# A change to a kernel

A Trainium2 kernel in Tile. Each change is traced through the code before it is run; then its result is given, and at the end why.

## The inputs

From the reference program:

~~~python
D_MODEL = 2048
BATCH = 1
SEQ = 512
DEPTH = 2
DEC_BATCH = 8
DEC_SEQ = 16
PAST_LEN = 256
CHUNK = 64
N_A = DEPTH // 2
N_B = DEPTH - N_A
EXPAND_A = 2
E_A = EXPAND_A * D_MODEL
POOL_WINDOWS = (2, 4, 8, 16)
N_POOL_GROUPS = len(POOL_WINDOWS)
G_A = E_A // N_POOL_GROUPS
POOL_PAD = max(POOL_WINDOWS) - 1
N_HEADS = 16
HEAD_DIM = D_MODEL // N_HEADS
W_B = N_HEADS * HEAD_DIM
Q_BLOCK = 128
EPS = 1e-6
F_BIAS_MEAN = 3.0
kernel_name = 'yoco_pool_fox_streaming_step'
_drawn_inputs = setup_inputs
def setup_inputs(seed: int = 0) -> dict:
    key = jax.random.key(seed)
    ks = jax.random.split(key, 20)
    f32 = jnp.float32
    nrm = lambda k, s: jax.random.normal(k, s, f32)
    return {
        'x_prompt': nrm(ks[0], (BATCH, SEQ, D_MODEL)),
        'x_sample': nrm(ks[1], (DEC_BATCH, DEC_SEQ, D_MODEL)),
        'cache_k': nrm(ks[2], (DEC_BATCH, PAST_LEN, N_HEADS, HEAD_DIM)),
        'cache_v': nrm(ks[3], (DEC_BATCH, PAST_LEN, N_HEADS, HEAD_DIM)),
        'cache_logf': jax.nn.log_sigmoid(F_BIAS_MEAN + nrm(ks[4], (DEC_BATCH, PAST_LEN, N_HEADS))),
        'state_pool': nrm(ks[5], (N_A, DEC_BATCH, POOL_PAD, E_A)),
        'norm_a': 1.0 + 0.02 * nrm(ks[6], (N_A, D_MODEL)),
        'w_in_a': nrm(ks[7], (N_A, D_MODEL, 2 * E_A)) * D_MODEL ** -0.5,
        'w_grp_a': nrm(ks[8], (N_A, N_POOL_GROUPS, G_A, G_A)) * G_A ** -0.5,
        'scale_a': 1.0 + 0.02 * nrm(ks[9], (N_A, E_A)),
        'w_out_a': nrm(ks[10], (N_A, E_A, D_MODEL)) * E_A ** -0.5,
        'norm_kv': 1.0 + 0.02 * nrm(ks[11], (D_MODEL,)),
        'w_kv': nrm(ks[12], (D_MODEL, 2 * W_B + N_HEADS)) * D_MODEL ** -0.5,
        'b_f': F_BIAS_MEAN + 0.1 * nrm(ks[13], (N_HEADS,)),
        'norm_b': 1.0 + 0.02 * nrm(ks[14], (N_B, D_MODEL)),
        'w_in_b': nrm(ks[15], (N_B, D_MODEL, 2 * W_B)) * D_MODEL ** -0.5,
        'w_out_b': nrm(ks[16], (N_B, W_B, D_MODEL)) * W_B ** -0.5,
        'norm_f': 1.0 + 0.02 * nrm(ks[17], (D_MODEL,)),
    }
def setup_inputs(seed=0):
    import zlib
    import numpy as np
    out = dict(_drawn_inputs(seed))
    spreads = {}
    factors = {'cache_logf': 8.6,
     'norm_a': 2.772,
     'scale_a': 5.918,
     'norm_kv': 2.903,
     'norm_b': 8.0,
     'norm_f': 7.971}
    for name, (base, spread) in spreads.items():
        noise = np.random.default_rng([zlib.crc32(name.encode()), seed]).standard_normal(out[name].shape)
        drawn = base * np.exp(spread * noise) if base else spread * noise
        out[name] = __import__('jax').numpy.asarray(drawn.astype(out[name].dtype))
    for name, factor in factors.items():
        out[name] = (out[name] * factor).astype(out[name].dtype)
    return out
~~~

## The kernel

This version passes the check below. Parts that the changes do not touch are left out, as marked.

~~~python
import numpy as np
from contextlib import ExitStack
import concourse.bass as bass
import concourse.tile as tile
from concourse import mybir
from concourse._compat import with_exitstack
from concourse.masks import make_identity
F32 = mybir.dt.float32
F32R = mybir.dt.float32r
AF = mybir.ActivationFunctionType
ALU = mybir.AluOpType
AX = mybir.AxisListType
PSUM = bass.MemoryType.PSUM
DRAM = bass.MemoryType.DRAM
P = 128
D = 2048
KT = D // P
NP = 512
NB = 8
NI = 16
NS = NB * NI
NT = NP + NS
TT = NT // P
HALF = NT // 2
E_A = 4096
G_A = 1024
PAST = 256
H = 16
PAD = 15
EPS = 1e-6
NEG = -1.0e30
SEG = PAD + NI
UW = PAD + NP + NB * SEG
@with_exitstack
def tile_yoco_step(ctx, tc, i, o):
    nc = tc.nc
    dma = nc.sync.dma_start
    store = nc.sync.dma_start
    const = ctx.enter_context(tc.tile_pool(name="const", bufs=1))
    big = ctx.enter_context(tc.tile_pool(name="big", bufs=1))
    wp = ctx.enter_context(tc.tile_pool(name="wp", bufs=1))
    dram = ctx.enter_context(tc.tile_pool(name="dram", bufs=1, space=DRAM))
    def csel(t, view, pattern, op, fill, base, cm):
        nc.gpsimd.affine_select(out=view, in_=view, pattern=pattern, compare_op=op, fill=fill, base=base,
                                channel_multiplier=cm)
    def newton_rsqrt(pool, v, r, shape, tag):
        a = pool.tile(shape, F32, tag=tag, name=tag)
        nc.scalar.activation(a, v, AF.Sqrt)
        nc.vector.reciprocal(r, a)
        nc.vector.tensor_tensor(a, r, r, op=ALU.mult)
        nc.vector.tensor_tensor(a, a, v, op=ALU.mult)
        nc.vector.tensor_scalar(a, a, -0.5, 1.5, op0=ALU.mult, op1=ALU.add)
# ... lines 53 to 60 stand in the diff
    cols = const.tile([P, 80], F32, name="cols")
    na_c, sc_c, nkv_c, nb_c = cols[:, 0:16], cols[:, 16:48], cols[:, 48:64], cols[:, 64:80]
    R = const.tile([P, NT], F32, name="R")
    ps = ctx.enter_context(tc.tile_pool(name="ps", bufs=1, space=PSUM))
    def split(hi, lo, x):
        nc.scalar.activation(hi, x, AF.Copy)
        nc.vector.tensor_tensor(lo, x, hi.bitcast(F32), op=ALU.subtract)
    def wchunk(src, nk, nn, scale=None):
        raw = wp.tile([P, nk, nn], F32, tag="raw", name="raw", bufs=4)
        dma(raw, src)
        if scale is not None:
            nc.vector.tensor_tensor(raw, raw, scale.unsqueeze(2).to_broadcast([P, nk, nn]), op=ALU.mult)
        hi = wp.tile([P, nk, nn], F32R, tag="whi", name="whi", bufs=3)
        lo = wp.tile([P, nk, nn], F32R, tag="wlo", name="wlo", bufs=3)
        split(hi, lo, raw)
        return hi, lo
    def mm3(acc_, wh, wl, xh, xl, first, last):
# ... lines 78 to 89 stand in the diff
    woutb = i["w_out_b"][0].rearrange("(kt p) n -> p kt n", p=P)
    wout = i["w_out_a"][0].rearrange("(kt p) n -> p kt n", p=P)
# ... lines 92 to 97 stand in the diff
            count[0] += 1
            if count[0] % 3 == 0:
                return psa.tile([P, 2, 512], F32, tag="mmx", name="mmx")
            return ps.tile([P, 2, 512], F32, tag="mm", name="mm", bufs=2)
        def load_rows(names, c0):
            rows = pa.tile([96, P], F32, tag="s0", name="rows")
            r0 = 0
            for nm in names:
                v = i[nm] if len(i[nm].shape) == 1 else i[nm][0]
                n = v.shape[0] // P
                dma(rows[r0 : r0 + n, :], v.rearrange("(r c) -> r c", c=P))
                r0 += n
            pc = tbank()
            transpose(pc[:, :r0], rows[:r0, :], r0)
            nc.vector.tensor_copy(cols[:, c0 : c0 + r0], pc[:, :r0])
        xq = [pa.tile([P, 4, TT, 256], F32, tag=t, name="xq") for t in ("dh", "dl")]
        ssq = pa.tile([P, TT, 2], F32, tag="mh", name="ssq", bufs=2)
        def load_eighth(e):
            x = xq[e // 4][:, e % 4]
            cs = slice(e * 256, (e + 1) * 256)
            dma(x[:, 4, :], i["x_sample"].rearrange("b s d -> (b s) d")[:, cs])
# ... lines 119 to 148 stand in the diff
            rs = pa.tile([P, TT], F32, tag="s1", name="rs")
            newton_rsqrt(pa, v, rs, [P, TT], "nr")
            for t in range(TT):
                dg = pa.tile([P, P], F32, tag="us", name="dg")
                nc.vector.tensor_scalar_mul(dg, ident, rs[:, t : t + 1])
# ... lines 154 to 164 stand in the diff
                        kk = 2 * c + k
# ... lines 166 to 195 stand in the diff
                    e0 = 2 * sh - 1
                    nc.vector.tensor_tensor(nx[:, e0:], cur[:, e0:], cur[:, e0 - sh : UW - sh], op=ALU.add)
                    cur, sh = nx, sh * 2
                dd = pa.tile([P, NT], F32, tag="tmp", name="dd")
                nc.vector.tensor_tensor(dd[:, : w - 1], cur[:, PAD : PAD + w - 1], inv[:, : w - 1], op=ALU.mult)
                nc.vector.tensor_tensor(dd[:, : w - 1], dd[:, : w - 1], ub[:, PAD : PAD + w - 1], op=ALU.subtract)
                nc.vector.scalar_tensor_tensor(dd[:, w - 1 : NP], cur[:, PAD + w - 1 : PAD + NP], 1.0 / w,
                                               ub[:, PAD + w - 1 : PAD + NP], op0=ALU.mult, op1=ALU.subtract)
                cseg = cur[:, PAD + NP :].rearrange("p (b s) -> p b s", s=SEG)
# ... lines 205 to 223 stand in the diff
            sg = pa.tile([P, 2, NT], F32, tag="sg", name="sg")
            for b in range(2):
                nc.vector.tensor_tensor(halves(sg[:, b, :]), pp[b][:, :, :HALF], halves(R), op=ALU.mult)
                nc.scalar.activation(sg[:, b, :], sg[:, b, :], AF.Silu)
            return sg
        def y_pair(g, p, sg):
            wg = i["w_grp_a"][0, g].rearrange("(kt p) n -> p kt n", p=P)
            pp = gemm_pair(wg[:, :, p * 2 * P : (p + 1) * 2 * P], 8, lambda k: (d8[0][:, k, :], d8[1][:, k, :]))
            mh = pa.tile([P, 2, NT], F32R, tag="mh", name="mh", bufs=2)
            ml = pa.tile([P, 2, NT], F32R, tag="ml", name="ml", bufs=2)
            for b in range(2):
                t = sg[:, b, :]
                e = g * 8 + p * 2 + b
                nc.vector.scalar_tensor_tensor(halves(t), pp[b][:, :, :HALF], sc_c[:, e : e + 1], halves(t), op0=ALU.mult,
                                               op1=ALU.mult)
                split(mh[:, b, :], ml[:, b, :], t)
            return mh, ml
        def out_pairs(g, p, m, after=None):
            k0 = g * 8 + p * 2
            for c in range(8):
                pp = gemm_pair(wout[:, k0 : k0 + 4, c * 2 * P : (c + 1) * 2 * P], 4,
                               lambda k: (m[k // 2][0][:, k % 2, :], m[k // 2][1][:, k % 2, :]))
                for b in range(2):
                    a = halves(acc[:, 2 * c + b, :])
                    nc.vector.tensor_tensor(a, pp[b][:, :, :HALF], a, op=ALU.add)
# ... lines 249 to 266 stand in the diff
            m = []
            for p in range(4):
                sg = gate_pair(g, p)
                if p == 2:
                    out_pairs(g, 0, m)
                    m = []
                m.append(y_pair(g, p, sg))
            pend = (g, 2, m)
        xh = big.tile([P, KT, NT], F32R, tag="xh", name="xh2")
        xl = big.tile([P, KT, NT], F32R, tag="xl", name="xl2")
        sq = pa.tile([P, NT], F32, tag="s0", name="sq")
        def after(k):
            split(xh[:, k, :], xl[:, k, :], acc[:, k, :])
            s = pa.tile([P, NT], F32, tag="tmp", name="sqk")
            if k == 0:
                nc.scalar.activation(sq, acc[:, k, :], AF.Square)
            else:
                nc.scalar.activation(s, acc[:, k, :], AF.Square)
# ... lines 285 to 296 stand in the diff
        psb = ctx2.enter_context(tc.tile_pool(name="psb", bufs=1, space=PSUM))
        Fq = pb.tile([P, 4, H], F32, name="Fq")
        FqS = pb.tile([P, 2, H], F32, name="FqS")
# ... lines 300 to 325 stand in the diff
                transpose(a[:, j * P : (j + 1) * P], t[:, j * P : (j + 1) * P])
            nc.scalar.activation(n[:, :4, :].rearrange("p t d -> p (t d)"), a, AF.Copy)
            yield
            b = tbank()
            transpose(b[:, :P], t[:, NP:NT])
# ... lines 331 to 338 stand in the diff
            kl = pb.tile([P, NP], F32R, tag="kl", name="kl")
            split(kh, kl, kt[:, :NP])
            return kt, kh, kl
        def v_block(h, kt):
            kn = pb.tile([P, TT, P], F32, tag="kn", name="kn")
            pp = proj(wkv, D + h * P, nkv_c, natural(kt, kn, o["k_prompt"], o["k_sample"], h))
            vt = pb.tile([P, NT], F32, tag="vt", name="vt")
            nc.vector.tensor_tensor(halves(vt), pp[:, :, :HALF], halves(R), op=ALU.mult)
            return vt
        def v_rows(h, vt, v):
            vn = pb.tile([P, TT, P], F32, tag="vn", name="vn")
            yield from natural(vt, vn, o["v_prompt"], o["v_sample"], h)
            vh = pb.tile([P, 3, P], F32R, tag="vh", name="vh")
            vl = pb.tile([P, 3, P], F32R, tag="vl", name="vl")
            split(vh, vl, vn[:, :3, :])
            v.extend((vn, vh, vl))
        def stream_rows(pi):
            for t in range(TT):
                for q in range(4):
                    a = tbank()
                    for j in range(4):
                        transpose(a[:, j * P : (j + 1) * P], acc[:, 4 * q + j, t * P : (t + 1) * P])
                    xr = pi.tile([P, 512], F32, tag="xr", name="xr", bufs=3)
                    nc.scalar.activation(xr, a, AF.Copy)
# ... lines 363 to 368 stand in the diff
            btri = pi.tile([P, NB, NI], F32, name="btri")
            nc.gpsimd.memset(btri, 1.0)
            csel(btri, btri, [[16, NB], [1, NI]], ALU.is_ge, 0.0, 0, -1)
            csel(btri, btri, [[-16, NB], [0, NI]], ALU.is_ge, 0.0, 0, 1)
            bm = pi.tile([P, NB], F32, name="bm")
            nc.gpsimd.memset(bm, 1.0)
            csel(bm, bm, [[-16, NB]], ALU.is_ge, 0.0, 0, 1)
            csel(bm, bm, [[16, NB]], ALU.is_ge, 0.0, 15, -1)
            sel2 = pi.tile([P, 2, 4, 32], F32, name="sel2")
            nc.gpsimd.memset(sel2, 0.0)
            csel(sel2, sel2[:, :, :, :NI], [[-64, 2], [-16, 4], [-1, NI]], ALU.not_equal, 1.0, 0, 1)
            cl = pi.tile([P, 2, NB, H], F32, name="cl")
            for kb in range(2):
                dma(cl[:, kb], i["cache_logf"][:, kb * P : (kb + 1) * P, :].rearrange("b p h -> p b h"))
            cl0, cl1 = (cl[:, kb].rearrange("p b h -> p (b h)") for kb in range(2))
            pcf = tbank()
            nc.tensor.matmul(pcf[:, :P], tri, cl0, start=True, stop=True)
            nc.tensor.matmul(pcf[:, P : 2 * P], ones, cl0, start=True, stop=False)
            nc.tensor.matmul(pcf[:, P : 2 * P], tri, cl1, start=False, stop=True)
            nc.tensor.matmul(pcf[:, 2 * P : 3 * P], ones, cl0, start=True, stop=False)
            nc.tensor.matmul(pcf[:, 2 * P : 3 * P], ones, cl1, start=False, stop=True)
            fc = pi.tile([P, 2, P], F32, name="fc")
            nc.vector.tensor_copy(fc, pcf[:, : 2 * P].rearrange("p (k n) -> p k n", n=P))
            tot = pi.tile([P, NB, H], F32, name="tot")
            nc.vector.tensor_tensor(tot, pcf[:, 2 * P : 3 * P].rearrange("p (b h) -> p b h", h=H),
                                    bm.unsqueeze(2).to_broadcast([P, NB, H]), op=ALU.mult)
            tots = pi.tile([P, H], F32, name="tots")
            nc.vector.tensor_reduce(tots, tot.rearrange("p b h -> p h b"), axis=AX.X, op=ALU.add)
            yield
            pft = tbank()
            for kb in range(2):
                transpose(pft[:, kb * P : (kb + 1) * P], fc[:, kb, :])
            fcs = pi.tile([P, PAST], F32, name="fcs")
            nc.vector.tensor_copy(fcs, pft[:, :PAST])
            dma(scC, fcs)
            yield
            pl = ps.tile([P, 2, 512], F32, tag="mm", name="pl", bufs=2)
            for k in range(KT):
                q = k % 4
                for n in range(2):
                    nc.tensor.matmul(pl[32 * q : 32 * q + 32, n, :HALF], wr[:, k, :], acc[:, k, n * HALF : (n + 1) * HALF],
                                     start=(k < 4), stop=(k >= 12))
            lt = pi.tile([P, NT], F32, name="lt")
            nc.vector.tensor_tensor(halves(lt), pl[:, :, :HALF], halves(R), op=ALU.mult)
            sel = pi.tile([P, H], F32, name="sel")
# ... lines 414 to 416 left out
            yield
            pz = tbank()
            for t in range(TT):
                nc.tensor.matmul(pz[:, t * H : (t + 1) * H], lt[:, t * P : (t + 1) * P], sel, start=True, stop=True)
            bf = pi.tile([P, H], F32, name="bf")
            dma(bf, i["b_f"].partition_broadcast(P))
            NZ = TT * H
            z = pi.tile([P, NZ], F32, name="z")
            nc.vector.tensor_tensor(z.rearrange("p (t h) -> p t h", h=H), pz[:, :NZ].rearrange("p (t h) -> p t h", h=H),
                                    bf.unsqueeze(1).to_broadcast([P, TT, H]), op=ALU.add)
# ... lines 427 to 471 left out
            pq = tbank()
# ... lines 473 to 480 left out
        pk = ctx2.enter_context(tc.tile_pool(name="pk", bufs=1))
# ... lines 482 to 493 left out
        def q_block(h, also=None):
            qt = pk.tile([P, NP], F32, tag="qt", name="qt")
            qs = qss[h % 2]
            pp = proj(winb, h * P, nb_c, also)
            sc = float(P) ** -0.5
            nc.vector.scalar_tensor_tensor(qt[:, :HALF], pp[:, 0, :HALF], sc, R[:, :HALF], op0=ALU.mult, op1=ALU.mult)
            nc.vector.scalar_tensor_tensor(qt[:, HALF:], pp[:, 1, : NP - HALF], sc, R[:, HALF:NP], op0=ALU.mult,
                                           op1=ALU.mult)
            nc.vector.scalar_tensor_tensor(qs[:, :, :NI], pp[:, 1, NP - HALF : HALF].rearrange("p (b s) -> p b s", s=NI), sc,
                                           R[:, NP:].rearrange("p (b s) -> p b s", s=NI), op0=ALU.mult, op1=ALU.mult)
            qh = pk.tile([P, NP], F32R, tag="qh", name="qh")
            ql = pk.tile([P, NP], F32R, tag="ql", name="ql")
            split(qh, ql, qt)
            return qt, qh, ql, qs.rearrange("p b s -> p (b s)")
        def gate_block(h, also=None):
            sg = pb.tile([P, NT], F32, tag="vt", name="sgb")
            pp = proj(winb, D + h * P, nb_c, also)
            nc.vector.tensor_tensor(halves(sg), pp[:, :, :HALF], halves(R), op=ALU.mult)
            nc.scalar.activation(sg, sg, AF.Silu)
            if h == H - 1:
                while work:
                    tick()
            nc.vector.tensor_tensor(og[:, h, :], og[:, h, :], sg, op=ALU.mult)
        def load_sums(h):
            fk = pk.tile([P, NP], F32, tag="fk", name="fk")
            dma(fk, scP[h].partition_broadcast(P))
            fs = pk.tile([P, 2, PAST + NS], F32, tag="fs", name="fs")
            for q in range(4):
                dma(fs[32 * q : 32 * q + 32, :, :PAST],
                    scC.rearrange("(g q h) k -> q h g k", g=2, q=4)[q, h].partition_broadcast(32))
            for g in range(2):
                dma(fs[:, g, PAST:], scN[h].partition_broadcast(P))
            return fk, fs
        def load_keys(h):
            kc = pk.tile([P, 2 * NB, P], F32, tag="kc", name="kc")
            dma(kc, i["cache_k"][:, :, h, :].rearrange("b (k p) d -> p (b k) d", p=P))
            return kc
        def load_values(h):
            vc = pk.tile([P, 2 * NB, P], F32, tag="vc", name="vc")
            dma(vc, i["cache_v"][:, :, h, :].rearrange("b (k p) d -> p (b k) d", p=P))
            return vc
        def attn(h, kt, kh, kl, v, q_, fk, fs, kc, vc):
# ... lines 536 to 553 left out
            def new(t):
# ... lines 555 to 569 left out
                rw = pk.tile([P, 1], F32, tag="rw", name="rw", bufs=2)
                nc.scalar.activation(s, s, AF.Exp, bias=mx, accum_out=rw)
                nc.vector.reciprocal(rw, rw)
                nc.vector.tensor_scalar_mul(s, s, rw)
            def turn_new(t):
                kw = (t + 1) * P
                ts = slice(t * P, kw)
                a = tbank()
                for j in range(t + 1):
                    transpose(a[:, j * P : (j + 1) * P], pr[t][:, j * P : (j + 1) * P])
                n = min(t + 1, 3)
                av = a[:, : n * P].rearrange("p (j q) -> p j q", q=P)
                nc.scalar.activation(pth[:, :n, ts], av, AF.Copy)
                nc.vector.tensor_tensor(ptl[:, :n, ts], av, pth[:, :n, ts].bitcast(F32), op=ALU.subtract)
                if t == 3:
                    nc.scalar.activation(pt3, a[:, 3 * P :], AF.Copy)
            kct = pk.tile([P, NB * P], F32, tag="kct", name="kct")
            turn_keys(kct, 0, 0)
            if h:
                yield
            turn_keys(kct, 0, 1)
            yield
            while not q_:
                yield
            qt, qh, ql, qsf = q_
            s2 = pk2.tile([P, 2, PAST + NS], F32, tag="s2", name="s2")
            pr = [pk2.tile([P, (t + 1) * P], F32, tag=f"p{t}", name="pr") for t in range(4)]
            running(kct, 0)
            new(0)
            yield
            kct = pk.tile([P, NB * P], F32, tag="kct", name="kct")
            turn_keys(kct, 1, 0)
            yield
            turn_keys(kct, 1, 1)
            yield
            new(1)
            yield
            running(kct, 1)
            nc.vector.tensor_tensor(s2[:, :, PAST:], s2[:, :, PAST:], smf, op=ALU.add)
            mx = pk.tile([P, 2], F32, tag="mx2", name="mx2", bufs=2)
            nc.vector.tensor_reduce(mx, s2, axis=AX.X, op=ALU.max, negate=True)
            rw = pk.tile([P, 2], F32, tag="rw2", name="rw2", bufs=2)
            for g in range(2):
                nc.scalar.activation(s2[:, g, :], s2[:, g, :], AF.Exp, bias=mx[:, g : g + 1], accum_out=rw[:, g : g + 1])
# ... lines 614 to 616 left out
            yield
            new(2)
            yield
            new(3)
            yield
            pth = pk2.tile([P, 3, NP], F32R, tag="pth", name="pth")
            ptl = pk2.tile([P, 3, NP], F32R, tag="ptl", name="ptl")
            turn_new(0)
            turn_new(1)
# ... lines 626 to 639 stand in the diff
            po = psb.tile([P, 512], F32, tag="s", name="po", bufs=2)
            for g in range(2):
                for q in range(4):
                    for kb in range(2):
                        nc.tensor.matmul(po[32 * q : 32 * q + 32, g * P : (g + 1) * P], pts[:, g, kb, 32 * q : 32 * q + 32],
                                         vc[:, 2 * (4 * g + q) + kb, :], start=(kb == 0), stop=False)
                nc.tensor.matmul(po[:, g * P : (g + 1) * P], pts[:, g, 2, :], vn[:, 4, :], start=False, stop=True)
                if g == 0:
                    yield
            ob = pk2.tile([P, 2, P], F32, tag="ob", name="ob")
            nc.vector.tensor_copy(ob, po[:, : 2 * P].rearrange("p (g d) -> p g d", g=2))
            yield
            op = psb.tile([P, 512], F32, tag="s", name="op", bufs=2)
            for j in range(3):
                js = slice(j * P, NP)
                nc.tensor.matmul(op[:, js], vh[:, j, :], pth[:, j, js], start=(j == 0), stop=False)
                nc.tensor.matmul(op[:, js], vh[:, j, :], ptl[:, j, js], start=False, stop=False)
                nc.tensor.matmul(op[:, js], vl[:, j, :], pth[:, j, js], start=False, stop=False)
            nc.tensor.matmul(op[:, 3 * P :], vn[:, 3, :], pt3, start=False, stop=True)
            nc.scalar.activation(og[:, h, :NP], op, AF.Copy)
            a = tbank()
            for g in range(2):
                transpose(a[:, g * P : (g + 1) * P], ob[:, g, :])
# ... lines 663 to 717 stand in the diff
        split(oh[:, h, :], ol[:, h, :], og[:, h, :])
    yn = big.tile([P, TT, D], F32, tag="acc", name="yn")
    with tc.tile_pool(name="pc", bufs=1) as pc, tc.tile_pool(name="psc", bufs=1, space=PSUM) as psc:
        nf = pc.tile([P, D], F32, name="nf")
        dma(nf, i["norm_f"].partition_broadcast(P))
        ssq = pc.tile([P, TT, 4], F32, name="ssq")
        def mmx(out, t, wh, wl, k, first, last):
            ts = slice(t * P, (t + 1) * P)
            nc.tensor.matmul(out, oh[:, k, ts], wh, start=first, stop=False)
            nc.tensor.matmul(out, ol[:, k, ts], wh, start=False, stop=False)
            nc.tensor.matmul(out, oh[:, k, ts], wl, start=False, stop=last)
        def rows_done(out, t, n):
            y = yn[:, t, n * 512 : (n + 1) * 512]
            nc.vector.tensor_tensor(y, out, y, op=ALU.add)
            junk = pc.tile([P, 512], F32, tag="junk", name="junk", bufs=2)
            nc.scalar.activation(junk, y, AF.Square, accum_out=ssq[:, t, n : n + 1])
            nc.vector.tensor_tensor(y, y, nf[:, n * 512 : (n + 1) * 512], op=ALU.mult)
        def finish_rows(t):
            v = pc.tile([P, 1], F32, tag="v", name="v", bufs=2)
            nc.vector.tensor_reduce(v, ssq[:, t, :], axis=AX.X, op=ALU.add)
            nc.vector.tensor_scalar(v, v, 1.0 / D, EPS, op0=ALU.mult, op1=ALU.add)
            r = pc.tile([P, 1], F32, tag="r", name="r", bufs=2)
            newton_rsqrt(pc, v, r, [P, 1], "n2")
            dst = o["y_prompt"][0][t * P : (t + 1) * P, :] if t < 4 else o["y_sample"].rearrange("b s d -> (b s) d")
            for q in range(2):
                c = slice(q * 1024, (q + 1) * 1024)
                if q:
                    nc.scalar.activation(yn[:, t, c], yn[:, t, c], AF.Copy, scale=r)
                else:
                    nc.vector.tensor_scalar_mul(yn[:, t, c], yn[:, t, c], r)
                store(dst[:, c], yn[:, t, c])
        for n in range(4):
            cs = slice(n * 512, (n + 1) * 512)
            dma(yn[:, :, cs], xres[:, :, cs])
            u = [ps.tile([P, 2, 512], F32, tag="mm", name="mmf", bufs=2) for _ in range(2)]
            f = psc.tile([P, 512], F32, tag="f", name="f", bufs=2)
            outs = [u[0][:, 0, :], u[0][:, 1, :], u[1][:, 0, :], u[1][:, 1, :], f]
            if n < 3:
                ws = []
                for k in range(H):
                    wh, wl = wchunk(woutb[:, k, cs].unsqueeze(1), 1, 512)
                    if k < H - 2:
                        for t in range(TT):
                            mmx(outs[t], t, wh[:, 0], wl[:, 0], k, k == 0, False)
                    else:
                        ws.append((wh, wl, k))
                for t in range(TT):
                    for wh, wl, k in ws:
                        mmx(outs[t], t, wh[:, 0], wl[:, 0], k, False, k == H - 1)
                    rows_done(outs[t], t, n)
            else:
                fh = pc.tile([P, H, 512], F32R, name="fh")
                fl = pc.tile([P, H, 512], F32R, name="fl")
                for k in range(H):
                    raw = wp.tile([P, 1, 512], F32, tag="raw", name="raw", bufs=4)
                    dma(raw, woutb[:, k, cs].unsqueeze(1))
# ... lines 774 to 800 left out
~~~

## The check

Each version is built for the chip and then run in the instruction-level simulator with its race detector on. The run must end, and the outputs must be finite and agree with the reference within bounds. A version can fail by a data race, a semaphore race, a deadlock, NaN or inf, wrong values, a read of memory that it has not written, or a refusal by the build. The simulator fills memory that was never written with NaN and refuses most reads of bytes that still belong to an earlier tile. Tile gives a tile its slot at its first write; tiles of one tag take their slots in the order in which the code first writes them, while other ready work may be reordered; a deadlock over slots is found when the kernel is built.

## Change 1, to the kernel above

~~~diff
--- before.py
+++ after.py
@@ -53,8 +53,6 @@
         nc.vector.tensor_tensor(r, r, a, op=ALU.mult)
     ident = const.tile([P, P], F32, name="ident")
     make_identity(nc, ident)
-    ones = const.tile([P, P], F32, name="ones")
-    nc.vector.memset(ones, 1.0)
     inv = const.tile([P, 16], F32, name="inv")
     for t in range(16):
         nc.vector.memset(inv[:, t : t + 1], 1.0 / (t + 1))
@@ -78,12 +76,36 @@
         for w, x, f, l in ((wh, xh, first, False), (wh, xl, False, False), (wl, xh, False, last)):
             for s in range(2):
                 nc.tensor.matmul(acc_[:, s, :HALF], w, x[:, s * HALF : (s + 1) * HALF], start=f, stop=l)
+    work = []
+    def tick():
+        while work:
+            try:
+                next(work[0])
+                return
+            except StopIteration:
+                work.pop(0)
+    def make_ones(pool, tag):
+        t = pool.tile([P, P], F32, tag=tag, name="ones")
+        nc.vector.memset(t, 1.0)
+        return t
     def halves(t):
         return t.rearrange("p (s n) -> p s n", s=2)
     def tbank():
         return ps.tile([P, 512], F32, tag="t", name="tb", bufs=2)
     def transpose(out, x, n=P):
         nc.tensor.transpose(out, x, ident[:n, :n])
+    def proj(src, c0, scale, also=None):
+        pp = ps.tile([P, 2, 512], F32, tag="mm", name="mmb", bufs=2)
+        for c in range(4):
+            wh, wl = wchunk(src[:, 4 * c : 4 * c + 4, c0 : c0 + P], 4, P, scale[:, 4 * c : 4 * c + 4])
+            for k in range(4):
+                kk = 4 * c + k
+                mm3(pp, wh[:, k, :], wl[:, k, :], xh[:, kk, :], xl[:, kk, :], kk == 0, kk == KT - 1)
+                if kk % 2:
+                    if also is not None and kk > 1:
+                        next(also, None)
+                    tick()
+        return pp
     win = i["w_in_a"][0].rearrange("(kt p) n -> p kt n", p=P)
     wkv = i["w_kv"].rearrange("(kt p) n -> p kt n", p=P)
     winb = i["w_in_b"][0].rearrange("(kt p) n -> p kt n", p=P)
@@ -92,6 +114,8 @@
     xh = big.tile([P, KT, NT], F32R, tag="xh", name="xh")
     xl = big.tile([P, KT, NT], F32R, tag="xl", name="xl")
     acc = big.tile([P, KT, NT], F32, tag="acc", name="acc")
+    ordered = ctx.enter_context(ExitStack())
+    ordered.enter_context(tc.manual_schedule(engines={mybir.EngineType.PE}))
     with tc.tile_pool(name="pa", bufs=1) as pa, tc.tile_pool(name="psa", bufs=1, space=PSUM) as psa:
         count = [0]
         def psmm():
@@ -119,30 +143,38 @@
             dma(x[:, :4, :], i["x_prompt"][0].rearrange("(t p) d -> p t d", p=P)[:, :, cs])
             if e == 0:
                 load_rows(("norm_a",), 0)
-            if e == 7:
-                load_rows(("scale_a", "norm_kv", "norm_b"), 16)
+        def turn_eighth(e):
+            x = xq[e // 4][:, e % 4]
             ks = slice(2 * e, 2 * e + 2)
             tp = ps.tile([P, 2, P], F32, tag="t", name="tp", bufs=2)
             for j in range(2):
                 transpose(tp[:, j, :], x[:, 4, j * P : (j + 1) * P])
-            nc.vector.tensor_copy(acc[:, ks, NP:], tp)
             xg = pa.tile([P, 2, P], F32, tag="tmp", name="xg")
             nc.vector.tensor_tensor(xg, tp, na_c[:, ks].unsqueeze(2).to_broadcast([P, 2, P]), op=ALU.mult)
             split(xh[:, ks, NP:], xl[:, ks, NP:], xg)
+            nc.scalar.activation(acc[:, ks, NP:], tp, AF.Copy)
+            yield
             for j in range(2):
                 k = 2 * e + j
-                tp = tbank()
+                if j:
+                    tp = psa.tile([P, 512], F32, tag="mmx", name="tpx")
+                else:
+                    tp = tbank()
                 for t in range(4):
                     transpose(tp[:, t * P : (t + 1) * P], x[:, t, j * P : (j + 1) * P])
                 nc.scalar.activation(xh[:, k, :NP], tp, AF.Copy, scale=na_c[:, k : k + 1])
                 nc.vector.scalar_tensor_tensor(xl[:, k, :NP], tp, na_c[:, k : k + 1], xh[:, k, :NP].bitcast(F32),
                                                op0=ALU.mult, op1=ALU.subtract)
-                nc.vector.tensor_copy(acc[:, k, :NP], tp)
-        def squares(q):
-            for t in range(TT):
-                junk = pa.tile([P, 4, 256], F32, tag="sg", name="junk")
-                nc.scalar.activation(junk, xq[q][:, :, t, :], AF.Square, accum_out=ssq[:, t, q : q + 1])
+                if j:
+                    nc.vector.tensor_copy(acc[:, k, :NP], tp)
+                else:
+                    nc.scalar.activation(acc[:, k, :NP], tp, AF.Copy)
+                yield
+        def squares(q, t):
+            junk = pa.tile([P, 4, 256], F32, tag="sg", name="junk")
+            nc.scalar.activation(junk, xq[q][:, :, t, :], AF.Square, accum_out=ssq[:, t, q : q + 1])
         def norm_rows():
+            ones = make_ones(pa, "s0")
             v = pa.tile([P, TT], F32, tag="st", name="v")
             nc.vector.tensor_reduce(v, ssq, axis=AX.X, op=ALU.add)
             nc.vector.tensor_scalar(v, v, 1.0 / D, EPS, op0=ALU.mult, op1=ALU.add)
@@ -154,11 +186,11 @@
                 pr = tbank()
                 nc.tensor.matmul(pr[:, :P], ones, dg, start=True, stop=True)
                 nc.vector.tensor_copy(R[:, t * P : (t + 1) * P], pr[:, :P])
-        def gemm_pair(src, nkt, xs, hook=None):
+        def gemm_pair(src, nkt, xs, before=None, hook=None):
             pp = [psmm(), psmm()]
             for c in range(nkt // 2):
-                if hook is not None:
-                    hook(c)
+                if before is not None:
+                    before(c)
                 wh, wl = wchunk(src[:, 2 * c : 2 * c + 2, :], 2, 2 * P)
                 for b in range(2):
                     for k in range(2):
@@ -166,30 +198,43 @@
                         xhi, xlo = xs(kk)
                         mm3(pp[b], wh[:, k, b * P : (b + 1) * P], wl[:, k, b * P : (b + 1) * P], xhi, xlo, kk == 0,
                             kk == nkt - 1)
+                        if hook is not None:
+                            hook(c, 2 * b + k)
+                    if hook is None:
+                        tick()
             return pp
         def xs(k):
             return xh[:, k, :], xl[:, k, :]
-        def u_pair(g, p, last, hook=None):
+        def u_pair(g, p, last, before=None, hook=None):
             c0 = g * G_A + p * 2 * P
             w = 2 << g
-            pp = gemm_pair(win[:, :, c0 : c0 + 2 * P], KT, xs, hook)
             st = pa.tile([NB * PAD, 2 * P], F32, tag="st", name="st")
             dma(st, i["state_pool"][0].rearrange("b s e -> (b s) e")[:, c0 : c0 + 2 * P])
-            po = pa.tile([NB * PAD, 2 * P], F32, tag="st", name="po")
+            prev = [None]
+            def states(c):
+                if before is not None:
+                    before(c)
+                if c == 7:
+                    prev[0] = tbank()
+                    for b in range(2):
+                        transpose(prev[0][:, b * P : b * P + NB * PAD], st[:, b * P : (b + 1) * P], NB * PAD)
+            pp = gemm_pair(win[:, :, c0 : c0 + 2 * P], KT, xs, states, hook)
+            uss = []
             for b in range(2):
+                us = pa.tile([P, NB * PAD], F32, tag="us", name="us")
+                uss.append(us)
                 ub = pa.tile([P, UW], F32, tag="ub", name="ub")
                 seg = ub[:, PAD + NP :].rearrange("p (b s) -> p b s", s=SEG)
                 nc.gpsimd.memset(ub[:, :PAD], 0.0)
-                tp = tbank()
-                transpose(tp[:, : NB * PAD], st[:, b * P : (b + 1) * P], NB * PAD)
-                nc.scalar.activation(seg[:, :, :PAD], tp[:, : NB * PAD].rearrange("p (b s) -> p b s", s=PAD), AF.Copy)
+                nc.scalar.activation(seg[:, :, :PAD], prev[0][:, b * P : b * P + NB * PAD].rearrange("p (b s) -> p b s", s=PAD),
+                                     AF.Copy)
                 nc.vector.tensor_tensor(ub[:, PAD : PAD + HALF], pp[b][:, 0, :HALF], R[:, :HALF], op=ALU.mult)
                 nc.vector.tensor_tensor(ub[:, PAD + HALF : PAD + NP], pp[b][:, 1, : NP - HALF], R[:, HALF:NP],
                                         op=ALU.mult)
                 nc.vector.tensor_tensor(seg[:, :, PAD:], pp[b][:, 1, NP - HALF : HALF].rearrange("p (b s) -> p b s", s=NI),
                                         R[:, NP:].rearrange("p (b s) -> p b s", s=NI), op=ALU.mult)
-                us = pa.tile([P, NB * PAD], F32, tag="us", name="us")
-                nc.vector.tensor_copy(us.rearrange("p (b s) -> p b s", s=PAD), seg[:, :, NI:])
+                nc.scalar.activation(us.rearrange("p (b s) -> p b s", s=PAD), seg[:, :, NI:], AF.Copy)
+                nc.scalar.activation(last[:, 2 * p + b, :], ub[:, NP : NP + PAD], AF.Copy)
                 cur, sh = ub, 1
                 for lv in range(g + 1):
                     nx = pa.tile([P, UW], F32, tag=f"s{lv % 2}", name="sw")
@@ -205,19 +250,28 @@
                 nc.vector.scalar_tensor_tensor(dd[:, NP:].rearrange("p (b s) -> p b s", s=NI), cseg[:, :, PAD:], 1.0 / w,
                                                seg[:, :, PAD:], op0=ALU.mult, op1=ALU.subtract)
                 split(d8[0][:, 2 * p + b, :], d8[1][:, 2 * p + b, :], dd)
+            work.append(pool_rows(g, p, uss, last))
+        def pool_rows(g, p, uss, last):
+            c0 = g * G_A + p * 2 * P
+            yield
+            yield
+            for b in range(2):
+                for _ in range(3):
+                    yield
                 tq = tbank()
-                transpose(tq[: NB * PAD, :P], us)
-                nc.scalar.activation(po[:, b * P : (b + 1) * P], tq[: NB * PAD, :P], AF.Copy)
-                nc.scalar.activation(last[:, 2 * p + b, :], ub[:, NP : NP + PAD], AF.Copy)
-                if p == 3 and b == 1:
-                    tq = tbank()
-                    transpose(tq[: 8 * PAD, :P], last.rearrange("p n s -> p (n s)"))
-                    pq = pa.tile([8 * PAD, P], F32, tag="us", name="pq")
-                    nc.scalar.activation(pq, tq[: 8 * PAD, :P], AF.Copy)
-                    for n in range(8):
-                        e0 = g * G_A + n * P
-                        store(o["pool_prompt"][0, 0][:, e0 : e0 + P], pq[n * PAD : (n + 1) * PAD, :])
-            store(o["pool_sample"][0].rearrange("b s e -> (b s) e")[:, c0 : c0 + 2 * P], po)
+                transpose(tq[: NB * PAD, :P], uss[b])
+                po = pa.tile([NB * PAD, P], F32, tag="po", name="po")
+                nc.scalar.activation(po, tq[: NB * PAD, :P], AF.Copy)
+                store(o["pool_sample"][0].rearrange("b s e -> (b s) e")[:, c0 + b * P : c0 + (b + 1) * P], po)
+            if p == 3:
+                yield
+                tq = tbank()
+                transpose(tq[: 8 * PAD, :P], last.rearrange("p n s -> p (n s)"))
+                pq = pa.tile([8 * PAD, P], F32, tag="po", name="pq")
+                nc.scalar.activation(pq, tq[: 8 * PAD, :P], AF.Copy)
+                for n in range(8):
+                    e0 = g * G_A + n * P
+                    store(o["pool_prompt"][0, 0][:, e0 : e0 + P], pq[n * PAD : (n + 1) * PAD, :])
         def gate_pair(g, p):
             c0 = E_A + g * G_A + p * 2 * P
             pp = gemm_pair(win[:, :, c0 : c0 + 2 * P], KT, xs)
@@ -249,18 +303,33 @@
                     if after is not None:
                         after(2 * c + b)
         d8 = []
+        turns = []
         def start(c):
-            load_eighth(c)
-            if c % 4 == 3:
-                squares(c // 4)
+            if c == 0:
+                load_eighth(0)
+                for _ in turn_eighth(0):
+                    pass
+            if c < 7:
+                load_eighth(c + 1)
+                turns.append(turn_eighth(c + 1))
+            else:
+                load_rows(("scale_a", "norm_kv", "norm_b"), 16)
+            for t in ((), (), (), (0,), (1,), (2,), (3,), (4,))[c]:
+                squares(0, t)
             if c == 7:
+                for t in range(TT):
+                    squares(1, t)
+        def start_turn(c, u):
+            if u < 3 and c < 7:
+                next(turns[-1], None)
+            if c == 7 and u == 3:
                 norm_rows()
                 d8.extend(pa.tile([P, 8, NT], F32R, tag=t, name=t) for t in ("dh", "dl"))
         pend = None
         for g in range(4):
             last = pa.tile([P, 8, PAD], F32, tag="pp", name="last")
             for p in range(4):
-                u_pair(g, p, last, start if g + p == 0 else None)
+                u_pair(g, p, last, *((start, start_turn) if g + p == 0 else ()))
                 if pend is not None:
                     out_pairs(*pend)
                     pend = None
@@ -285,12 +354,18 @@
                 nc.vector.tensor_tensor(sq, sq, s, op=ALU.add)
         out_pairs(*pend, after)
         R = const.tile([P, NT], F32, tag="R", name="R2")
-        v = pa.tile([P, NT], F32, tag="ub", name="v2")
-        for s in range(2):
-            pr = tbank()
-            nc.tensor.matmul(pr[:, :HALF], ones, sq[:, s * HALF : (s + 1) * HALF], start=True, stop=True)
-            nc.vector.tensor_scalar(v[:, s * HALF : (s + 1) * HALF], pr[:, :HALF], 1.0 / D, EPS, op0=ALU.mult, op1=ALU.add)
-        newton_rsqrt(pa, v, R, [P, NT], "s1")
+        def norm_stream():
+            ones = make_ones(pa, "us")
+            v = pa.tile([P, NT], F32, tag="ub", name="v2")
+            yield
+            for s in range(2):
+                pr = tbank()
+                nc.tensor.matmul(pr[:, :HALF], ones, sq[:, s * HALF : (s + 1) * HALF], start=True, stop=True)
+                nc.vector.tensor_scalar(v[:, s * HALF : (s + 1) * HALF], pr[:, :HALF], 1.0 / D, EPS, op0=ALU.mult,
+                                        op1=ALU.add)
+            newton_rsqrt(pa, v, R, [P, NT], "s1")
+        work.append(norm_stream())
+        pk0 = proj(wkv, 0, nkv_c)
     xres = dram.tile([P, TT, D], F32, name="xres")
     with ExitStack() as ctx2:
         pb = ctx2.enter_context(tc.tile_pool(name="pb", bufs=1))
@@ -300,26 +375,6 @@
         scP = dram.tile([H, NP], F32, name="scP")
         scC = dram.tile([P, PAST], F32, name="scC")
         scN = dram.tile([H, NS], F32, name="scN")
-        work = []
-        def tick():
-            while work:
-                try:
-                    next(work[0])
-                    return
-                except StopIteration:
-                    work.pop(0)
-        def proj(src, c0, scale, also=None):
-            pp = ps.tile([P, 2, 512], F32, tag="mm", name="mmb", bufs=2)
-            for c in range(4):
-                wh, wl = wchunk(src[:, 4 * c : 4 * c + 4, c0 : c0 + P], 4, P, scale[:, 4 * c : 4 * c + 4])
-                for k in range(4):
-                    kk = 4 * c + k
-                    mm3(pp, wh[:, k, :], wl[:, k, :], xh[:, kk, :], xl[:, kk, :], kk == 0, kk == KT - 1)
-                    if kk % 2:
-                        if also is not None and kk > 1:
-                            next(also, None)
-                        tick()
-            return pp
         def natural(t, n, p_out, s_out, h):
             a = tbank()
             for j in range(4):
@@ -331,8 +386,9 @@
             nc.scalar.activation(n[:, 4, :], b[:, :P], AF.Copy)
             store(p_out[0, :, h, :].rearrange("(t p) d -> p t d", p=P), n[:, :4, :])
             store(s_out[:, :, h, :].rearrange("b s d -> (b s) d"), n[:, 4, :])
-        def k_block(h):
-            pp = proj(wkv, h * P, nkv_c)
+        def k_block(h, pp=None):
+            if pp is None:
+                pp = proj(wkv, h * P, nkv_c)
             kt = pb.tile([P, NT], F32, tag="kt", name="kt", bufs=2)
             nc.vector.tensor_tensor(halves(kt), pp[:, :, :HALF], halves(R), op=ALU.mult)
             kh = pb.tile([P, NP], F32R, tag="kh", name="kh")
@@ -363,6 +419,7 @@
                     dma(xres[:, t, q * 512 : (q + 1) * 512], xr)
                     yield
         def forget(pi, wr):
+            ones = make_ones(pi, "ones")
             tri = pi.tile([P, P], F32, name="tri")
             nc.gpsimd.memset(tri, 1.0)
             csel(tri, tri, [[1, P]], ALU.is_ge, 0.0, 0, -1)
@@ -626,14 +683,14 @@
             pt3 = pk2.tile([P, P], F32, tag="p0", name="pt3")
             yield
             pts = pk2.tile([P, 2, 3, P], F32, tag="pts", name="pts")
+            turn_new(2)
+            yield
             for g in range(2):
                 a = tbank()
                 for j in range(3):
                     transpose(a[:, j * P : (j + 1) * P], s2[:, g, j * P : (j + 1) * P])
                 nc.scalar.activation(pts[:, g].rearrange("p j n -> p (j n)"), a[:, : 3 * P], AF.Copy)
                 yield
-            turn_new(2)
-            yield
             turn_new(3)
             yield
             vn, vh, vl = v
@@ -663,55 +720,55 @@
             nc.scalar.activation(og[:, h, NP:].rearrange("p (b s) -> p b s", s=NI),
                                  a[:, : 2 * P].rearrange("p (b s) -> p b s", s=32)[:, :, :NI], AF.Copy)
             yield
-        with tc.manual_schedule(engines={mybir.EngineType.PE}):
-            with tc.tile_pool(name="pi", bufs=1) as pi:
-                wr = pi.tile([P, KT, 32], F32, name="wr")
-                nc.gpsimd.memset(wr, 0.0)
-                dma(wr[:, :, :H], wkv[:, :, 2 * D : 2 * D + H])
-                nc.vector.tensor_tensor(wr[:, :, :H], wr[:, :, :H], nkv_c.unsqueeze(2).to_broadcast([P, KT, H]), op=ALU.mult)
-                rows = stream_rows(pi)
-                fg = forget(pi, wr)
-                ks_ = k_block(0)
-                work.append(rows)
-                vt = v_block(0, ks_[0])
-                work.clear()
-                next(fg)
-                next(rows)
-                next(rows)
-                next(fg)
-                next(fg)
+        with tc.tile_pool(name="pi", bufs=1) as pi:
+            wr = pi.tile([P, KT, 32], F32, name="wr")
+            nc.gpsimd.memset(wr, 0.0)
+            dma(wr[:, :, :H], wkv[:, :, 2 * D : 2 * D + H])
+            nc.vector.tensor_tensor(wr[:, :, :H], wr[:, :, :H], nkv_c.unsqueeze(2).to_broadcast([P, KT, H]), op=ALU.mult)
+            rows = stream_rows(pi)
+            fg = forget(pi, wr)
+            ks_ = k_block(0, pk0)
+            work.append(rows)
+            vt = v_block(0, ks_[0])
+            work.clear()
+            next(fg)
+            next(rows)
+            next(rows)
+            next(fg)
+            next(fg)
+            v, q_ = [], []
+            kc, vc = load_keys(0), load_values(0)
+            def both(*gens):
+                for a in gens[0]:
+                    for g in gens[1:]:
+                        next(g, None)
+                    yield
+                for g in gens[1:]:
+                    for a in g:
+                        yield
+            work.append(both(fg, rows))
+            q_.extend(q_block(0, v_rows(0, vt, v)))
+            while work:
+                tick()
+            sums = load_sums(0)
+        pk2 = ctx2.enter_context(tc.tile_pool(name="pk2", bufs=1))
+        og = big.tile([P, H, NT], F32, tag="acc", name="og")
+        for h in range(H):
+            if h:
+                kc, sums = load_keys(h), load_sums(h)
+                ks_ = k_block(h)
+                vt = v_block(h, ks_[0])
                 v, q_ = [], []
-                kc, vc = load_keys(0), load_values(0)
-                def both(*gens):
-                    for a in gens[0]:
-                        for g in gens[1:]:
-                            next(g, None)
-                        yield
-                    for g in gens[1:]:
-                        for a in g:
-                            yield
-                work.append(both(fg, rows))
-                q_.extend(q_block(0, v_rows(0, vt, v)))
-                while work:
-                    tick()
-                sums = load_sums(0)
-            pk2 = ctx2.enter_context(tc.tile_pool(name="pk2", bufs=1))
-            og = big.tile([P, H, NT], F32, tag="acc", name="og")
-            for h in range(H):
-                if h:
-                    kc, sums = load_keys(h), load_sums(h)
-                    ks_ = k_block(h)
-                    vt = v_block(h, ks_[0])
-                    v, q_ = [], []
-                    rows_ = v_rows(h, vt, v)
-                    if h < H - 1:
-                        gate_block(h - 1, rows_)
-                    vc = load_values(h)
-                work.append(attn(h, *ks_, v, q_, *sums, kc, vc))
-                if h:
-                    q_.extend(q_block(h, None if h < H - 1 else rows_))
-            gate_block(H - 2)
-            gate_block(H - 1)
+                rows_ = v_rows(h, vt, v)
+                if h < H - 1:
+                    gate_block(h - 1, rows_)
+                vc = load_values(h)
+            work.append(attn(h, *ks_, v, q_, *sums, kc, vc))
+            if h:
+                q_.extend(q_block(h, None if h < H - 1 else rows_))
+        gate_block(H - 2)
+        gate_block(H - 1)
+    ordered.close()
     oh = big.tile([P, H, NT], F32R, tag="xh", name="oh")
     ol = big.tile([P, H, NT], F32R, tag="xl", name="ol")
     for h in range(H):
~~~

### Trace

1. The hunks in order.
 - `ones` leaves `const`; `work`, `tick` and `proj` move up to the kernel's top level, and `make_ones` is new there.
 - PE `manual_schedule` now opens before `pa` and closes through `ordered.close()`.
 - `load_eighth` is split. `turn_eighth` is a generator using tags `t`, `mmx` and `tmp`; `squares` takes one `t`.
 - `norm_rows` makes `ones` in tag `s0`.
 - `gemm_pair` gains `before`, `hook` and ticks.
 - `u_pair` transposes the state at c=7 into one bank, `prev[0]`. The row outputs move to `pool_rows`, tag `po`.
 - `start`/`start_turn` spread the first load.
 - `norm_stream` runs during `pk0 = proj(wkv, 0, nkv_c)`, and `k_block` takes `pp`.
 - `forget` makes its own `ones` in `pi`. In `attn`, `turn_new(2)` moves before the `pts` loop. The tail is dedented.

2. First gemm, operands. At c=0, `start(0)` loads eighth 0, turns it completely, then loads eighth 1 and appends its generator. Chunk 0 reads kk=0,1, which `turn_eighth(0)` wrote. Hooks u=0,1,2 advance eighth 1: the sample part, then j=0 (k=2), then j=1 (k=3). Three `next` calls reach the third `yield`, with all the writes before it. Chunk 1 reads kk=2,3. At c=3 the hooks turn eighth 4 (`xq[1][:, 0]`, loaded at that chunk's start) for chunk 4. At c=6 eighth 7 is turned for kk=14,15. At c=7 `u < 3 and c < 7` is false and nothing is left to turn. Every `xh`/`xl` slice is written before its reader.

3. Squares. `squares(0, 0)` runs at c=3. Eighth 3 was loaded at c=2, so `xq[0]` is full. t=1..4 follow at c=4..7, and `squares(1, t)` runs for all t at c=7, after eighth 7 was loaded at c=6. All ten `ssq` columns are written before `norm_rows` at c=7, u=3. `na_c` is loaded at e=0 before any turn. `scale_a`, `norm_kv` and `norm_b` fill 32+16+16 rows, columns 16 to 79, before `y_pair` uses them.

4. Could `tpx` in tag `mmx` (one slot) collide with an open accumulator? The first `pp = [psmm(), psmm()]` gives counts 1 and 2, both tag `mm`. Count 3, the first `mmx`, belongs to `u_pair(0, 1)`. The open groups hold the `mm` banks and the turns use `t` and `mmx`, so no `first_mm` of a turn touches their bits. Banks stay at 4 + 2 + 2 = 8.

5. `norm_rows` under a fixed PE order. `prev[0]` holds one `t` slot from c=7 until `seg[:, :, :PAD]` is copied for b=1, which waits for R through `ub` of b=0. The five `pr = tbank()` tiles need slots meanwhile. Allocation comes from a free pool, so they pass one after another through the other slot, each released by its DVE copy. Tag `st`: the state tile's readers are the c=7 transposes, queued before the hook at u=3, so `v` gets that slot. Tag `s0`: `rows` of `start(7)` is released by its transpose, then `ones` takes it, and `nx` later. `dg` passes through `us` one matmul at a time. No circle here.

6. Deferred `us`, the tightest place. `us` has one slot (`pa` has bufs=1), yet `uss` holds two tiles. Write of us1 waits for `transpose(tq[: NB * PAD, :P], uss[0])`, which stands later in the code, in the next gemm. Trip of `pool_rows(0, 0)` in `u_pair(0, 1)`: ticks 1 and 2 meet the two leading yields, 3 to 5 the inner three, tick 6 (c=2, b=1) transposes us0, and tick 9 (c=4, b=0) us1. Does PE need anything before tick 6 that hangs on us1? The accumulators are counts 3 (`mmx`) and 4 (`mm`). Count 4 needs the first pair's slot, whose reads write `ub` of b=0. Even the second pair's `pp[1]` is read into `ub` of b=1, which needs `ub` of b=0 released. Its readers are us0, `last` and the DVE sums, none on us1. Weight chunks use `raw`, `whi` and `wlo`, independent of `us`.

7. The us1 copy is on ACT, and only PE is held to program order. So the weight splits that stand later may go first, as ready work may be reordered, and us1 is placed after the tick 6 transpose. `ub` of b=1 stays live until then. In the code, its successor `ub` is first written after the whole next gemm, past tick 9. That closes the circle in question.

8. Other neighbours of `pool_rows`. After `u_pair(g, 3)` comes `gate_pair(g, 0)`, 16 ticks: us0 at 6, us1 at 9, the `last` rows at 10. `last` is complete, written at p=0..3, and tag `pp` is reused only at the next g. After `u_pair(1, 0)` comes `out_pairs` with four ticks per gemm: us0 in the second, us1 in the third. Those gemms read the `m` of the previous group, complete already, and three accumulator slots rotate through DVE adds. A `tq` never meets a waiting `prev[0]` of its own gemm, since the rows end by tick 10 and `prev` comes at c=7, after tick 14. Even beside an older `prev` there are two slots.

9. Row data. `po` is [120, 128] and goes to columns `c0 + b * P` on, the same 256 columns in two halves. `prev[0][:, b * P : b * P + 120]` spans columns 0 to 119 and 128 to 247, read back with the same offsets. Values agree.

10. Ordered PE in the gate part. `mh`/`ml` have two slots. The third `y_pair` (p=2) follows `out_pairs(g, 0, m)`, which frees the first two. The pending pair is consumed after `u_pair(g+1, 0)`, before the next `y_pair`. PE order agrees with release order.

11. `norm_stream`. The `work` list is empty before it, since `pool_rows(3, 3)` ended in `gate_pair(3, 0)`. In `proj`, tick 1 (kk=1) writes `ones` in `us`. Tick 2 (kk=3) runs both matmuls on `sq`, complete after `after(15)`, and the Newton step into R2. Tick 3 pops it, all inside `pa`. `proj` reads the rebound names `xh`, `xl`, so it takes xh2 and xl2. Old R's readers, in `u_pair` and the gates, are earlier. `pk0` lies in `ps`, which outlives `psa`, and `k_block(0, pk0)` reads it before another two `mm` tiles are demanded. Tags `ub`, `us` and `s1` hold 3100, 512 and 3100 bytes, enough for 2560, 512 and 2560.

12. Space: `const` loses 512 bytes, `pa` gains `po` at 512, and `pi` gains `ones` at 512. Each phase ends at no growth. The printed `ones` uses in `forget` have their local name; whether lines left out outside it use `ones` cannot be seen.

13. `attn`: `turn_new(2)` needs `pr[2]` from `new(2)`, already made. The number of yields is unchanged. `pt3` in tag `p0` is first written in `turn_new(3)`, after `turn_new(0)` released `pr[0]`. All of pth that `op` reads is still written before `op`.

14. Engines: the new ACT reads of PSUM write fp32 SBUF, which the Trainium skill's PSUM page allows. `tp` is read by DVE and ACT in one bank, and Tile serialises same-bank pairs of engines. Nesting: `ordered` closes after `ctx2`, with `pa` and `pi` inside it.

15. Weighing: no fault is established. The riskiest access is the write of us1 into a single slot whose release comes later in the code. It closes because the tick 6 transpose precedes everything on PE that needs us1, and ACT is not under manual order. The forecast is a pass, with a slot deadlock as the remaining risk.

Verdict before the run: it passes the check (chance of passing: 77 in 100).

### Result

The version passed the check.

## Why change 1 passed

A near version deadlocked:

~~~text
DeadlockException: Deadlock detected!
Tile ub_943 (needed by I-944, InstMemset from kernel.py::226) is waiting for a slot of tag 'ub' (without tag= or offset=, a tile's tag is its name) of pool 'pa' (bufs=1); all of that tag's slots are held by ub_926.
Tile po_692 (needed by I-767, InstActivation from kernel.py::262) is waiting for a slot of tag 'st' of pool 'pa' (bufs=1); all of that tag's slots are held by st_670.
Tile tb_892 (needed by I-893, InstMatmult from kernel.py::96) is waiting for a slot of tag 't' of pool 'ps' (bufs=2); all of that tag's slots are held by tb_765, tb_816.
[cut]
~~~

From that version to this one (the hunks that bear on the fault; 2 others are left out):

~~~diff
--- before.py
+++ after.py
@@ -249,8 +251,7 @@
                                                seg[:, :, PAD:], op0=ALU.mult, op1=ALU.subtract)
                 split(d8[0][:, 2 * p + b, :], d8[1][:, 2 * p + b, :], dd)
-            work.append(pool_rows(g, p, us, last))
-        def pool_rows(g, p, us, last):
+            work.append(pool_rows(g, p, uss, last))
+        def pool_rows(g, p, uss, last):
             c0 = g * G_A + p * 2 * P
-            po = pa.tile([NB * PAD, 2 * P], F32, tag="st", name="po")
             yield
             yield
@@ -259,12 +260,13 @@
                     yield
                 tq = tbank()
-                transpose(tq[: NB * PAD, :P], us[:, b, :])
-                nc.scalar.activation(po[:, b * P : (b + 1) * P], tq[: NB * PAD, :P], AF.Copy)
-            store(o["pool_sample"][0].rearrange("b s e -> (b s) e")[:, c0 : c0 + 2 * P], po)
+                transpose(tq[: NB * PAD, :P], uss[b])
+                po = pa.tile([NB * PAD, P], F32, tag="po", name="po")
+                nc.scalar.activation(po, tq[: NB * PAD, :P], AF.Copy)
+                store(o["pool_sample"][0].rearrange("b s e -> (b s) e")[:, c0 + b * P : c0 + (b + 1) * P], po)
             if p == 3:
                 yield
                 tq = tbank()
                 transpose(tq[: 8 * PAD, :P], last.rearrange("p n s -> p (n s)"))
-                pq = pa.tile([8 * PAD, P], F32, tag="st", name="pq")
+                pq = pa.tile([8 * PAD, P], F32, tag="po", name="pq")
                 nc.scalar.activation(pq, tq[: 8 * PAD, :P], AF.Copy)
                 for n in range(8):
~~~

The easiest place to break was the deferred rows, which run inside the next gemm. That gemm's `st` tile is written by `dma(st, ...)` before it starts, and is released only by the transposes at `c == 7`.

The near version declared `po` with `tag="st"` at the top of `pool_rows`. Its first write, the activation from `tq`, comes at tick 6 (c=2), after the new `st` took the only slot. The message shows this: `po_692` waits on `st_670`. The `tq` tiles of ticks 6 and 9, likely `tb_765` and `tb_816`, then stay unread and hold both `t` slots. The matmult needing `tb_892`, likely the `c == 7` transpose into `prev[0]`, finds none. The `c == 7` transposes are the readers of `st_670`, so `st_670` is never released. The `ub_943` wait is likely a consequence, since `ub_926` needs the copy from `prev[0]`.

Here `po = pa.tile([NB * PAD, P], F32, tag="po", name="po")` has a slot of its own, released by its `store`. The activation drains `tq`, and the `t` slots are free by c=7.

The rule is that a slot is given at first write and held until the tile's last access; when no other slot of the tag can come free, that access may not itself depend on the waiter, directly or through other waits. It comes from the stated check and the message.

On a chip. No chip run of this version is shown, and a pass in the simulator leaves that open.

The trace in hindsight. The reasons cover part of the real risk. Steps 5 to 7 sorted the slot waits under fixed PE order and closed the `us` circle with the tick 6 transpose. Step 8 counted the `t` slots but never asked whether the activation draining `tq` could get a `po` slot. Step 9 checked only `po`'s columns and step 12 only its bytes, so the own tag, which step 1 names, was never tied to the slot wait it removes.

Step 11 is false in "Tick 3 pops it": `norm_stream` has one `yield`, so tick 2 runs to its end and pops it. The result settles the deadlock doubt of step 15. Step 12's doubt about other uses of `ones` rested on left-out lines; the pass settles it.

To carry over. When a tile's writes are deferred into a later gemm under fixed PE order, list which tile of its tag is first written before it, and check that this tile's last reader does not stand behind PSUM slots that the deferred copy must drain.
